# A change to a kernel

A Trainium2 kernel in raw Bass. Each change is traced through the code before it is run; then its result is given, and at the end why.

## The inputs

From the reference program:

~~~python
D_MODEL = 1024
BATCH = 1
SEQ = 1024
DEPTH = 1
D_MIX = D_MODEL
D_LRU = D_MIX // 2
LRU_BLOCKS = 8
LRU_BLOCK = D_LRU // LRU_BLOCKS
LRU_C = 8.0
CONV_W = 4
CONV_LEFT = 2
N_ATT_HEADS = 4
D_ATT = D_MIX - D_LRU
HEAD_DV = D_ATT // N_ATT_HEADS
HEAD_DK = HEAD_DV // 2
QK_W = N_ATT_HEADS * 2 * HEAD_DK
D_IN_PROJ = 2 * D_LRU + 2 * QK_W + D_ATT
SPLITS = [D_LRU, 2 * D_LRU, 2 * D_LRU + QK_W, 2 * D_LRU + 2 * QK_W]
N_BUCKETS = 32
MAX_DISTANCE = 128
Q_BLOCK = 128
N_EXPERTS = 16
EC_FACTOR = 2
D_FF_EXPERT = D_MODEL
EPS = 1e-6
D_PLE = 256
D_MIX_2 = 2 * D_MODEL
D_SSM = D_MIX_2 // 2
D_CONF = D_MIX_2 - D_SSM
SSM_HEAD_DIM = 64
SSM_HEADS = D_SSM // SSM_HEAD_DIM
SSM_GROUPS = 2
SSM_HPG = SSM_HEADS // SSM_GROUPS
SSM_STATE = 128
SSM_CONV_K = 4
CHUNK = 128
CONF_K = 31
LN_EPS = 1e-5
RMS_EPS = 1e-5
COLS = (D_SSM,
        D_SSM,
        SSM_GROUPS * SSM_STATE,
        SSM_GROUPS * SSM_STATE,
        SSM_HEADS,
        2 * D_CONF,
        D_CONF)
def setup_inputs(seed=0):
    out = dict(first_inputs(seed))
    for name, value in second_inputs(seed + 1).items():
        if name != "x":
            out[name + "_2"] = value
    return out
def setup_inputs(seed=0):
    import zlib
    import numpy as np
    out = dict(_drawn_inputs(seed))
    spreads = {}
    factors = {'lru_b_a': 2.707,
     'g_q': 8.0,
     'g_k': 8.0,
     'lambda_qk': 4.237,
     'g_attn_out': 6.791,
     'rel_bias': 4.001,
     'g_norm2': 3.363}
    for name, (base, spread) in spreads.items():
        noise = np.random.default_rng([zlib.crc32(name.encode()), seed]).standard_normal(out[name].shape)
        drawn = base * np.exp(spread * noise) if base else spread * noise
        out[name] = jnp.asarray(drawn.astype(out[name].dtype))
    for name, factor in factors.items():
        out[name] = (out[name] * factor).astype(out[name].dtype)
    return out
~~~

## The kernel

This version passes the check below. Parts that the changes do not touch are left out, as marked.

~~~python
import math
import numpy as np
import concourse.bass as bass
from concourse import mybir
from contextlib import ExitStack
F32 = mybir.dt.float32
F32R = mybir.dt.float32r
U32 = mybir.dt.uint32
ALU = mybir.AluOpType
ACT = mybir.ActivationFunctionType
AX = mybir.AxisListType
P = 128
D = 1024
S = 1024
KD = D // P
NT = S // P
HALF = 512
EPS = 1e-6
NLRU = 4
HEADS = 4
DK = 64
# ... lines 22 to 27 left out
SH = 16
HPG = 8
# ... lines 30 to 33 left out
NU = 3
# ... lines 35 to 40 left out
def program(nc, A, one_hot, out):
# ... lines 42 to 49 left out
    def cols(w, c0, n=HALF):
# ... lines 51 to 78 left out
    U_OUT2 = len(units)
# ... lines 80 to 84 left out
    with ctx:
# ... lines 86 to 88 left out
        def sem(name, kept=False):
            s = nc.alloc_semaphore(name=name)
            if not kept:
                first_block_sems.append(s)
            return s
        W_BASE = -(-nc.sbuf_base // 64) * 64
        W = sb("W", [P, NU, KD * HALF])
        ring = [W[:, s, :].rearrange("p (k n) -> p k n", k=KD) for s in range(NU)]
        ARENA = -(-nc.sbuf_base // 64) * 64
        arena = sb("arena", [P, 38 * 1024 + 64])
        def rounded(name, first, shape):
            return nc.alloc_sbuf_tensor_at(name, shape, F32R, offset=ARENA + first * 4096)
        ident = sb("ident", [P, P])
        ones = sb("ones", [P, P])
        tri = sb("tri", [P, P])
        keep = sb("keep", [P, 3 * P])
# ... lines 105 to 108 left out
        Q = ctx.enter_context(nc.psum_tensor("Q", [P, 8, HALF], F32))
        def tiles(first, count=1, width=1024):
            a = arena[:, first * 1024:first * 1024 + count * width]
            return a.rearrange("p (k n) -> p k n", k=count) if count > 1 else a
        def bank2(pair):
            return Q[:, 2 * pair:2 * pair + 2, :].rearrange("p a b -> p (a b)")
# ... lines 115 to 143 left out
        VROWS = 42
        vecs = sb("vecs", [P, 12, VROWS])
        dt_cols = small_cols(2)
        skip_col = small_cols(KD)
# ... lines 148 to 200 left out
        def home_of(u):
            if U_MOE <= u < U_IN2:
                q = (u - U_MOE) % MOE_SLOTS
                return (U_MOE + q) % NU if q < NU else q
            return (U_OUT2 + (u - U_OUT2) % 2) % NU if u >= U_OUT2 else u % NU
# ... lines 206 to 272 left out
        with nc.Block() as block:
# ... lines 274 to 282 left out
            def _(act):
# ... lines 284 to 308 left out
                for k in (2, 5, 7):
                    nc.scalar.activation(hT[:, k], hT[:, k], ACT.Identity, bias=mod_cols[:, k:k + 1],
                                         scale=mod_cols[:, KD + k:KD + k + 1])
# ... lines 312 to 410 left out
        with nc.Block() as block:
# ... lines 412 to 420 left out
            def _(pe):
# ... lines 422 to 435 left out
                for j in range(8):
                    d, m = j // 4, j % 4
                    for g in range(2):
                        n = 8 + 3 * j + g
                        pair_free(pe, n)
                        for half in range(2):
                            for q in range(2):
                                rows = slice(DK * q, DK * q + DK)
# ... lines 444 to 509 left out
            def _(act):
# ... lines 511 to 518 left out
                for j in range(8):
# ... lines 520 to 529 left out
                    c0 = NLRU * d + m
# ... lines 531 to 561 left out
        with nc.Block() as block:
# ... lines 563 to 633 left out
            def _(act):
                def part(i):
# ... lines 636 to 692 left out
        TURNS = HEADS * NT
# ... lines 694 to 702 left out
        with nc.Block() as block:
            @block.tensor
            def _(pe):
                def scores(i):
                    h, t = divmod(i, NT)
                    for j in range(2):
                        if i:
                            pe.wait_ge(max_ready, 2 * (i - 1) + j + 1)
                        rows = slice(DK * j, DK * j + DK)
# ... lines 712 to 742 left out
            def _(dve):
                def maxima(i):
                    h, t = divmod(i, NT)
                    bias = bias_all[:, h, P * (NT - 1 - t):P * (NT - 1 - t) + S]
# ... lines 747 to 866 left out
        with nc.Block() as block:
# ... lines 868 to 883 left out
            def _(pe):
                def product(n, t, w):
                    i = NT * n + t
                    if i >= 4:
                        pe.wait_ge(x2_part, i - 3)
                    for k in range(KD):
                        mixT = y_lru[:, k] if k < NLRU else att[:, k - NLRU]
                        ins = nc.tensor.matmul(Q[:, i % 4, :], mixT[:, P * t:P * t + P], w[:, k],
                                               start=k == 0, stop=k == KD - 1)
                    ins.then_inc(out_mm, 1)
# ... lines 894 to 1051 left out
        with nc.Block() as block:
# ... lines 1053 to 1064 left out
            def _(pe):
# ... lines 1066 to 1075 left out
                def product(r, j, bank, high, low):
                    pe.wait_ge(*low_level(r, j))
                    wh, wl = split_of(r, j)
                    for k in range(2):
                        kx = 2 * (j % 4) + k
                        for x, w in ((high, wh), (high, wl), (low, wh)):
                            for n in range(2):
                                ins = nc.tensor.matmul(Q[:, bank + n, :], x[:, kx], w[:, k, HALF * n:HALF * n + HALF],
                                                       start=kx == 0 and x is high and w is wh,
                                                       stop=kx == KD - 1 and x is low)
                    ins.then_inc(moe_mm, 1)
# ... lines 1087 to 1173 left out
            def _(dve):
# ... lines 1175 to 1196 left out
                def outputs(e, first=False):
                    gate = gval[:, e:e + 1] if isinstance(e, int) else gval[:, bass.ds(e, 1)]
# ... lines 1199 to 1277 left out
        with nc.Block() as block:
# ... lines 1279 to 1292 left out
            def _(act):
# ... lines 1294 to 1307 left out
                rows = [(0, A["conf_conv_w_2"][0]), (31, A["conf_conv_b_2"]), (32, A["ssm_conv_w_2"][0]),
# ... lines 1309 to 1321 left out
            def _(pe):
# ... lines 1323 to 1331 left out
                for m in range(12):
                    bank, c0 = 4 + m // 6, VROWS * (m % 6)
# ... lines 1334 to 1337 left out
            def _(dve):
# ... lines 1339 to 1344 left out
                for t in range(NT):
# ... lines 1346 to 1354 left out
                    nc.vector.scalar_tensor_tensor(xt[:, t], xt[:, t], rstd[:, t:t + 1], emb_b,
                                                   ALU.mult, ALU.add).then_inc(emb_ready, 1)
# ... lines 1357 to 1369 left out
        conf = tiles(8, KD)
        bc_conv = tiles(33, 4)
        raw = tiles(37)
        w2_high = [rounded(f"w2_high{j}", f, [P, KD, P]) for j, f in enumerate((7, 32))]
        ring_low = nc.alloc_sbuf_tensor_at("ring_low", [P, NU, KD, HALF], F32R, offset=W_BASE)
# ... lines 1375 to 1427 left out
        def split_of2(i):
            if chunks[i][0] == "dt":
                return dt_w[:], w2_high[i % 2][:, :, 0:SH], w2_high[i % 2][:, :, SH:2 * SH]
            u, c0 = chunk_of(chunks[i])
# ... lines 1432 to 1439 left out
        with nc.Block() as block:
# ... lines 1441 to 1453 left out
            def _(pe):
                for n, (kind, m) in enumerate(order):
# ... lines 1456 to 1489 left out
                    if kind == "dt":
                        high, low, rows = w2_high[i % 2][:, :, 0:SH], w2_high[i % 2][:, :, SH:2 * SH], slice(0, SH)
                    else:
                        u, c0 = chunk_of((kind, m))
                        high, low, rows = w2_high[i % 2][:], ring_low[:, u % NU, :, c0:c0 + P], slice(0, P)
# ... lines 1495 to 1503 left out
            def _(act):
# ... lines 1505 to 1508 left out
                def high_part(i):
# ... lines 1510 to 1515 left out
                    nc.scalar.activation(high, src, ACT.Copy).then_inc(split_high, 1)
                def squares():
                    act.wait_ge(in2_mm, place["mean", 0] + 1)
                    for k in range(KD):
# ... lines 1520 to 1522 left out
                        nc.scalar.activation(conf_sq[k % 2], conf[:, k], ACT.Square).then_inc(sq_ready2, 1)
                def conf_silu(k):
                    act.wait_ge(conf_scaled, k + 1)
                    nc.scalar.activation(conf[:, k], conf[:, k], ACT.Silu, bias=vecs[:, k, 38:39],
                                         scale=vecs[:, k, 37:38]).then_inc(conf_act, 1)
                nc.scalar.activation(dt_cols[:, 1:2], dt_cols[:, 1:2], ACT.Exp).then_inc(rate_ready, 1)
                for todo, what in act_list:
                    if todo == "high":
                        high_part(what)
                        if what == DT_AT + 3:
                            act.wait_ge(dt_folded, 16 * NT)
                            s_link(nc.scalar.activation(dt_e, dt_f, ACT.Abs))
                            nc.scalar.activation(dt_e, dt_e, ACT.Exp, scale=-1.0).then_inc(dt_exp, 1)
                        if what == DT_AT + 4:
                            act.wait_ge(seg_shift, 1)
                            nc.scalar.activation(dt_q, dt_q, ACT.Exp, scale=-1.0).then_inc(seg_e, 1)
# ... lines 1539 to 1575 left out
                    if kind == "dt":
                        act.wait_ge(in2_s, s_level[what])
                        for c in range(NT):
                            act.dma_start(dt_f[SH * c:SH * c + SH], dt_x[:, P * c:P * c + P]).then_inc(dt_folded, 16)
# ... lines 1580 to 1587 left out
            def _(dve):
# ... lines 1589 to 1600 left out
                def gated_value(what):
                    n, m = place[what], what[1]
                    dve.wait_ge(in2_mm, n + 1)
                    dve.wait_ge(in2_s, s_level["gate", m])
                    nc.vector.scalar_tensor_tensor(u_sb[:, m % U_HELD], bank2(n % 4), vecs[:, m, 40:41],
                                                   sig, ALU.add, ALU.mult).then_inc(in2_v, 1)
# ... lines 1607 to 1628 left out
                def low_part(i):
                    src, high, low = split_of2(i)
                    dve.wait_ge(split_high, i + 1)
                    nc.vector.tensor_tensor(low, src, high.bitcast(F32), ALU.subtract).then_inc(split_low, 1)
# ... lines 1633 to 1646 left out
                for p, what in enumerate(chunks):
# ... lines 1648 to 1656 left out
                    if what == ("value", 2):
                        dve.wait_ge(in2_mm, place["turn", 0] + 1)
                        nc.vector.tensor_copy(keep[:], Q[:, 2 * (place["turn", 0] % 4), 0:3 * P]).then_inc(in2_v, 1)
# ... lines 1660 to 1676 left out
                for k in range(KD):
                    nc.vector.scalar_tensor_tensor(conf[:, k], bank2(n % 4), -1.0 / D, conf[:, k],
                                                   ALU.mult, ALU.add).then_inc(centred, 1)
                dve.wait_ge(centred, KD)
                nc.vector.tensor_copy(mv[:, 0:1], conf[:, 0, 0:1]).then_inc(in2_v, 1)
                for m in (6, 7):
                    low_part(chunks.index(("z", m)))
                dve.wait_ge(in2_s, s_level["var", 0])
                v_link(nc.vector.reciprocal(conf_rs, conf_rs))
                for k in range(KD):
                    nc.vector.tensor_tensor(conf[:, k], conf[:, k], conf_rs, ALU.mult).then_inc(conf_scaled, 1)
                for k in range(KD):
                    dve.wait_ge(conf_act, k + 1)
                    dve.wait_ge(cg_in[k % 4], 16 * (k // 4 + 1))
                    nc.vector.tensor_tensor(conf[:, k], conf[:, k], cg_sb[k % 4], ALU.mult).then_inc(cg_used, 1)
                dve.wait_ge(cg_used, KD)
# ... lines 1693 to 1701 stand in the diff
        decayed = [tiles(2), spare[:, 0], spare2[:, 0]]
        grown = [tiles(3), spare[:, 1], spare2[:, 1]]
        x_dt = [tiles(4), spare[:, 2], spare2[:, 2]]
        state = tiles(32)
        turned = [arena[:, 37 * 1024 + 256 * j:37 * 1024 + 256 * j + 256] for j in range(2)]
        cb = arena[:, 37 * 1024 + 512:37 * 1024 + 768].rearrange("p (g n) -> p g n", g=2)
        xs_in = [sem(f"xs_in{n}") for n in range(2)]
        sel_ready, cs_in = sem("sel_ready"), sem("cs_in")
# ... lines 1710 to 1722 stand in the diff
                sync.dma_start(csT.rearrange("h (c n) -> h c n", n=P), cs_rows.rearrange("(c h) n -> h c n", h=SH))\
                    .then_inc(cs_in, 16)
                for n, cols_n in enumerate((slice(0, 2 * P), slice(2 * P, S))):
                    sync.dma_start(xs[:, :, cols_n], spill[12:20, :, cols_n].rearrange("m p n -> p m n"))\
                        .then_inc(xs_in[n], 16)
            @block.gpsimd
            def _(pool):
                g_link(nc.gpsimd.memset(sel, 1.0))
                nc.gpsimd.affine_select(out=sel, in_=sel, compare_op=ALU.is_equal, fill=0.0, base=0,
                                        pattern=[[-1, SH], [0, P]], channel_multiplier=1).then_inc(sel_ready, 1)
            @block.tensor
            def _(pe):
                def chunk(c):
                    cols_c = slice(P * c, P * c + P)
                    if c:
                        pe.wait_ge(xw_ready, 2 * c)
                        pe.wait_ge(turned_ready, c)
                        pe.wait_ge(cb_ready, c)
                    if c == 2:
                        pe.wait_ge(xs_in[1], 16)
                    for k in range(KD):
                        nc.tensor.transpose(Q[:, k // 4, P * (k % 4):P * (k % 4) + P], xs[:, k, cols_c], ident[:])
# ... lines 1745 to 1751 stand in the diff
                    c, g = divmod(i, 2)
                    if i:
                        pe.wait_ge(grown_ready, i)
                    for h in range(HPG):
                        ins = nc.tensor.matmul(Q[:, 4 + h // 4, P * (h % 4):P * (h % 4) + P], sel[:, HPG * g + h],
                                               csT[:, P * c:P * c + P], start=True, stop=True)
                    ins.then_inc(bc_mm, 1)
# ... lines 1759 to 1781 stand in the diff
                        if i:
                            pe.wait_ge(state_ready, i)
                        nc.tensor.matmul(Q[:, 7, :], turned[c % 2][:, P * g:P * g + P], x_dt[i % 3][:, HALF:],
                                         start=True, stop=True).then_inc(st_mm, 1)
# ... lines 1786 to 1790 left out
                for i in range(STEPS):
                    if i % 2 and i + 1 < STEPS:
                        chunk(i // 2 + 1)
                    if i + 1 < STEPS:
                        broadcast(i + 1)
# ... lines 1796 to 1804 stand in the diff
                        act.wait_ge(chunk_mm, c + 1)
# ... lines 1806 to 1855 stand in the diff
                    c, g = divmod(i, 2)
                    g3 = grown[i % 3].rearrange("p (h n) -> p h n", h=HPG)
                    d3 = decayed[i % 3].rearrange("p (h n) -> p h n", h=HPG)
                    dve.wait_ge(grown_ready, i + 1)
                    v_link(nc.vector.tensor_copy(decay_of(i), g3[:, :, P - 1:P]))
                    dve.wait_ge(cb_ready, c + 1)
                    nc.vector.tensor_tensor(g3, g3, over_heads(bc_conv[:, 2 + g, P * c:P * c + P]), ALU.mult)
                    dve.wait_ge(decay_ready, i + 1)
                    dve.wait_ge(xw_ready, i + 1)
                    nc.vector.tensor_tensor(d3, d3, over_heads(cb[:, g]), ALU.mult).then_inc(m_ready, 1)
                def decay_of(i):
                    return chunk_decay[:, HPG * (i % 2):HPG * (i % 2) + HPG].rearrange("p (h o) -> p h o", o=1)
                def update(i):
                    c, g = divmod(i, 2)
                    if c < NT - 1:
                        dve.wait_ge(st_mm, i + 1)
                        dve.wait_ge(y_mm, i + 1)
                        sg = state[:, HALF * g:HALF * g + HALF]
                        s3 = sg.rearrange("p (h n) -> p h n", h=HPG)
# ... lines 1875 to 1889 stand in the diff
        gated_y, ysq_ready, ysum_ready, ysum_mm, yroot_ready = (sem(n) for n in (
            "gated_y", "ysq_ready", "ysum_ready", "ysum_mm", "yroot_ready"))
# ... lines 1892 to 1898 stand in the diff
        p_sb = tiles(8, NT, 256)
        pT = tiles(10, 2)
        w_ple = tiles(12, 2)
        ln2_g, ln2_b = tiles(14), tiles(15)
        gate_sb = [tiles(32), tiles(33)]
        res_in = [sem(f"res_in{j}") for j in range(2)]
# ... lines 1905 to 1911 stand in the diff
        p_tr, pT_ready = sem("p_tr"), sem("pT_ready")
# ... lines 1913 to 1922 stand in the diff
            used_at[U_PLE + n] = (gate_mm, NT * (n + 1))
        def tile_cols(t):
            return slice(P * t, P * t + P)
        def root_2(act, t):
            act.wait_ge(var2, t + 1)
            nc.scalar.activation(rstd[:, t:t + 1], mv[:, 1:2], ACT.Sqrt, bias=eps5_col).then_inc(root2_, 1)
        with nc.Block() as block:
            @block.sync
            def _(sync):
# ... lines 1932 to 1934 left out
                for dst, v in ((b_out, A["b_out_2"][0]), (ln1_g, A["ln1_g_2"][0])):
# ... lines 1936 to 1939 left out
                for t in (0, 4):
                    sync.dma_start(res[:, t:t + 3], rows_of[:, t:t + 3]).then_inc(res_in[0], 16)
                sync.wait_ge(ysum_mm, 1)
                for t in (3, 7):
                    sync.dma_start(res[:, t], rows_of[:, t]).then_inc(res_in[1], 16)
                sync.wait_ge(res_scaled, NT)
                sync.dma_start(ln1_b, bc_row(A["ln1_b_2"][0], D)).then_inc(ln1_b_in, 16)
                send_units(sync, U_OUT2 + 4)
                sync.dma_start(p_sb, A["p_2"][0, 0].rearrange("(t p) q -> p t q", p=P)).then_inc(p_in, 16)
                sync.dma_start(w_ple, A["w_ple_proj_2"][0].rearrange("(k p) n -> p k n", p=P)).then_inc(tail_in, 16)
                for dst, v in ((ln2_g, A["ln2_g_2"][0]), (ln2_b, A["ln2_b_2"][0])):
                    sync.dma_start(dst, bc_row(v, D)).then_inc(tail_in, 16)
                send_units(sync, U_END)
                for t in range(NT):
                    sync.wait_ge(out_ready, t + 1)
                    sync.dma_start(out[0, P * t:P * t + P], res[:, t]).then_inc(out_stored, 16)
# ... lines 1956 to 1962 stand in the diff
                        pool.wait_ge(unit_high_ready, KD * s + k + 1)
                        nc.gpsimd.tensor_tensor(low, src, high, ALU.subtract).then_inc(unit_low_ready, 1)
            @block.tensor
            def _(pe):
                def product(s, t, bank, high, low, first=0, end=KD):
# ... lines 1968 to 1974 stand in the diff
                                                   stop=k == end - 1 and x is low)
                    return ins
                def turn_h1(t):
                    pe.wait_ge(h1_ready, t + 1)
                    if t >= 2:
                        pe.wait_ge(h1T_low_ready, t - 1)
                    for k in range(KD):
                        ins = nc.tensor.transpose(Q[:, 2 * (t % 2) + k // 4, P * (k % 4):P * (k % 4) + P],
                                                  res[:, t, P * k:P * k + P], ident[:])
                    ins.then_inc(h1_tr, 1)
# ... lines 1985 to 1991 left out
                for s in range(2):
                    for t in range(NT):
                        i = NT * s + t
                        if s == 0:
                            pe.wait_ge(conf_low_ready, t + 1)
                        if i >= CONF_BANKS:
                            pe.wait_ge(res_part, i - CONF_BANKS + 1)
# ... lines 1999 to 2040 stand in the diff
                    u = U_OUT2 + s
                    slot = home_of(u)
                    act.wait_ge(w_ready[slot], unit_level(u))
                    if s >= 2:
                        act.wait_ge(*used_at[u - 2])
                    if s in (2, 3):
                        for k in range(KD):
                            ins = nc.scalar.activation(ring[slot][:, k], ring[slot][:, k], ACT.Copy,
                                                       scale=vecs[:, k, 39:40])
                        s_link(ins)
                    for k in range(KD):
                        nc.scalar.activation(unit_high[s % 2][:, k], ring[slot][:, k], ACT.Copy)\
                            .then_inc(unit_high_ready, 1)
                def y_high_part(t):
                    act.wait_ge(out2_mm, NT + t + 1)
                    nc.scalar.activation(y_high[:, :, tile_cols(t)], y_ssm[:, :, tile_cols(t)], ACT.Copy)\
                        .then_inc(y_high_ready, 1)
                def h1_high_part(t):
                    act.wait_ge(h1_tr, t + 1)
                    nc.scalar.activation(h1T_high[:, :, tile_cols(t)],
                                         bank2(t % 2).rearrange("p (k n) -> p k n", k=KD), ACT.Copy)\
                        .then_inc(h1T_high_ready, 1)
                unit_high_part(0)
                for b in range(KD):
                    act.wait_ge(gated_y, b + 1)
                    nc.scalar.activation(z_sb[:, b], y_ssm[:, b], ACT.Square).then_inc(ysq_ready, 1)
                unit_high_part(1)
                act.wait_ge(ysum_mm, 1)
                nc.scalar.activation(y_rs, Q[:, 7, 0:2 * NT], ACT.Sqrt, bias=eps5_col, scale=1.0 / HALF)\
                    .then_inc(yroot_ready, 1)
                unit_high_part(2)
                for t in range(NT):
                    y_high_part(t)
                unit_high_part(3)
# ... lines 2075 to 2096 stand in the diff
            @block.vector
            def _(dve):
                def normed(t, g, b, var, root, ready):
                    norm_stats(t, res[:, t])
                    nc.vector.tensor_copy(mx[:, 0:1], mv[:, 0:1]).then_inc(var, 1)
                    dve.wait_ge(root, t + 1)
                    dve.wait_ge(var, t + 1)
                    v_link(nc.vector.reciprocal(rstd[:, t:t + 1], rstd[:, t:t + 1]))
                    v_link(nc.vector.scalar_tensor_tensor(res[:, t], res[:, t], mv[:, 0:1], g, ALU.subtract, ALU.mult))
# ... lines 2106 to 2111 stand in the diff
                        .then_inc(conf_low_ready, 1)
                def gate_y(b):
                    dve.wait_ge(z_in[b // 4], 16)
                    nc.vector.tensor_tensor(y_ssm[:, b], y_ssm[:, b], z_sb[:, b], ALU.mult).then_inc(gated_y, 1)
                def square_sum(g):
                    for j in range(3):
                        dve.wait_ge(ysq_ready, 4 * g + 4)
                        ins = nc.vector.tensor_tensor(z_sb[:, 4 * g + 3], z_sb[:, 4 * g + 3], z_sb[:, 4 * g + j], ALU.add)
# ... lines 2120 to 2122 left out
                def y_low_part(t):
                    dve.wait_ge(y_high_ready, t + 1)
                    nc.vector.tensor_tensor(y_low[:, :, tile_cols(t)], y_ssm[:, :, tile_cols(t)],
                                            y_high[:, :, tile_cols(t)].bitcast(F32), ALU.subtract).then_inc(y_low_ready, 1)
                def h1_low_part(t):
                    dve.wait_ge(h1T_high_ready, t + 1)
                    nc.vector.tensor_tensor(h1T_low[:, :, tile_cols(t)],
# ... lines 2130 to 2147 stand in the diff
                    for t in range(NT):
                        i, half = NT * s + t, slice(HALF * s, HALF * s + HALF)
                        if s == 0:
                            dve.wait_ge(res_in[t % 4 // 3], 32)
                            nc.vector.scalar_tensor_tensor(res[:, t], res[:, t], ALPHA, b_out, ALU.mult, ALU.add)\
                                .then_inc(res_scaled, 1)
                            dve.wait_ge(res_scaled, t + 1)
                        dve.wait_ge(out2_mm, i + 1)
                        nc.vector.tensor_tensor(res[:, t, half], res[:, t, half], Q[:, i % CONF_BANKS, :], ALU.add)\
                            .then_inc(res_part, 1)
                        if s == 1 and t:
                            y_low_part(t - 1)
                    if s == 0:
                        dve.wait_ge(yroot_ready, 1)
# ... lines 2162 to 2185 stand in the diff
                    for t in range(NT):
                        i, half = NT * n + t, slice(HALF * n, HALF * n + HALF)
# ... lines 2188 to 2194 stand in the diff
                        if n == 1:
                            dve.wait_ge(ple_read, i + 1)
                            if t == 0:
                                dve.wait_ge(tail_in, 48)
                            normed(t, ln2_g, ln2_b, var2, root2_, out_ready)
# ... lines 2200 to 2205 left out
def kernel(**inputs):
# ... lines 2207 to 2221 left out
~~~

## The check

Each version is built for the chip and then run in the instruction-level simulator with its race detector on. The run must end, and the outputs must be finite and agree with the reference within bounds. A version can fail by a data race, a semaphore race, a deadlock, NaN or inf, wrong values, a read of memory that it has not written, or a refusal by the build. The simulator fills memory that was never written with NaN and refuses most reads of bytes that still belong to an earlier tile.

## Change 1, to the kernel above

~~~diff
--- before.py
+++ after.py
@@ -1693,9 +1693,10 @@
         STEPS = 2 * NT
         xs = tiles(24, KD)
         y_ssm = xs
-        conf_high = rounded("conf_high", 16, [P, KD, S])
-        skip_diag = tiles(7).rearrange("p (k n) -> p k n", k=KD)
-        skip_ready = sem("skip_ready")
+        Y_BANKS = (6, 3)
+        conf_high, conf_low = rounded("conf_high", 16, [P, KD, S]), rounded("conf_low", 8, [P, KD, S])
+        conf_high_ready, conf_low_ready = sem("conf_high_ready"), sem("conf_low_ready")
+        relu_ready = sem("relu_ready")
         csT = tiles(6)[0:SH]
         sel = arena[0:SH, 0:SH * P].rearrange("p (h n) -> p h n", h=SH)
         spare, spare2 = (W[:, (U_OUT2 + j) % NU, :].rearrange("p (j n) -> p j n", j=4) for j in (2, 1))
@@ -1710,13 +1711,10 @@
         chunk_mm, bc_mm, y_mm, st_mm = sem("chunk_mm"), sem("bc_mm"), sem("y_mm"), sem("st_mm")
         turned_ready, grown_ready, decay_ready, y_out = (sem(n) for n in ("turned_ready", "grown_ready",
                                                                           "decay_ready", "y_out"))
-        cb_ready, seg_ready, xw_ready, m_ready, state_ready = (sem(n) for n in (
-            "cb_ready", "seg_ready", "xw_ready", "m_ready", "state_ready"))
-        def evac_y(act, i):
+        cb_ready, xw_ready, m_ready, state_ready = (sem(n) for n in ("cb_ready", "xw_ready", "m_ready", "state_ready"))
+        def segment_cols(j, i):
             c, g = divmod(i, 2)
-            act.wait_ge(y_mm, i + 1)
-            nc.scalar.activation(y_ssm[:, 4 * g:4 * g + 4, P * c:P * c + P],
-                                 Q[:, 6, :].rearrange("p (m n) -> p m n", m=4), ACT.Copy).then_inc(y_out, 1)
+            return keep[:, P * j + SH * c + HPG * g:P * j + SH * c + HPG * g + HPG]
         with nc.Block() as block:
             @block.sync
             def _(sync):
@@ -1745,7 +1743,7 @@
                     for g in range(2):
                         nc.tensor.transpose(Q[:, 2, P * g:P * g + P], bc_conv[:, g, cols_c], ident[:])
                     for g in range(2):
-                        ins = nc.tensor.matmul(Q[:, 3, P * g:P * g + P], bc_conv[:, g, cols_c],
+                        ins = nc.tensor.matmul(Q[:, 2, 2 * P + P * g:3 * P + P * g], bc_conv[:, g, cols_c],
                                                bc_conv[:, 2 + g, cols_c], start=True, stop=True)
                     ins.then_inc(chunk_mm, 1)
                 def broadcast(i):
@@ -1759,23 +1757,18 @@
                 def outputs(i):
                     c, g = divmod(i, 2)
                     pe.wait_ge(m_ready, i + 1)
-                    if i:
-                        pe.wait_ge(y_out, i)
+                    if i >= 2:
+                        pe.wait_ge(y_out, i - 1)
                     if c:
                         pe.wait_ge(state_ready, i - 1)
-                    if i == 0:
-                        pe.wait_ge(skip_ready, 1)
+                    bank = Y_BANKS[i % 2]
                     for h in range(HPG):
-                        if h % 2 == 0:
-                            m = h // 2
-                            nc.tensor.matmul(Q[:, 6, P * m:P * m + P], skip_diag[:, 4 * g + m],
-                                             xs[:, 4 * g + m, P * c:P * c + P], start=True, stop=False)
                         rows, c0 = slice(DK * (h % 2), DK * (h % 2) + DK), P * (h // 2)
                         hs = slice(DK * h, DK * h + DK)
-                        ins = nc.tensor.matmul(Q[rows, 6, c0:c0 + P], x_dt[i % 3][:, hs],
-                                               decayed[i % 3][:, P * h:P * h + P], start=False, stop=c == 0)
+                        ins = nc.tensor.matmul(Q[rows, bank, c0:c0 + P], x_dt[i % 3][:, hs],
+                                               decayed[i % 3][:, P * h:P * h + P], start=True, stop=c == 0)
                         if c:
-                            ins = nc.tensor.matmul(Q[rows, 6, c0:c0 + P], state[:, HALF * g + DK * h:HALF * g + DK * h + DK],
+                            ins = nc.tensor.matmul(Q[rows, bank, c0:c0 + P], state[:, HALF * g + DK * h:HALF * g + DK * h + DK],
                                                    grown[i % 3][:, P * h:P * h + P], start=False, stop=True)
                     ins.then_inc(y_mm, 1)
                     if c < NT - 1:
@@ -1796,9 +1789,6 @@
                     outputs(i)
             @block.scalar
             def _(act):
-                for b in range(KD):
-                    ins = nc.scalar.activation(skip_diag[:, b], ident[:], ACT.Copy, scale=skip_col[:, b:b + 1])
-                ins.then_inc(skip_ready, 1)
                 for i in range(STEPS):
                     c, g = divmod(i, 2)
                     if g == 0:
@@ -1806,50 +1796,57 @@
                         if c >= 2:
                             act.wait_ge(st_mm, 2 * (c - 1))
                         nc.scalar.activation(turned[c % 2], Q[:, 2, 0:256], ACT.Copy).then_inc(turned_ready, 1)
-                    act.wait_ge(seg_ready, i + 1)
+                    act.wait_ge(bc_mm, i + 1)
                     if i >= 3:
                         act.wait_ge(y_mm, i - 2)
+                    cs_col = segment_cols(1, i)
+                    for h in range(HPG):
+                        ins = nc.scalar.activation(decayed[i % 3][:, P * h:P * h + P],
+                                                   Q[:, 4 + h // 4, P * (h % 4):P * (h % 4) + P],
+                                                   ACT.Relu, bias=cs_col[:, h:h + 1], scale=-1.0)
+                    ins.then_inc(relu_ready, 1)
                     nc.scalar.activation(grown[i % 3], bank2(2), ACT.Exp).then_inc(grown_ready, 1)
-                    nc.scalar.activation(decayed[i % 3], decayed[i % 3], ACT.Exp).then_inc(decay_ready, 1)
-                    if i:
-                        evac_y(act, i - 1)
+                    act.wait_ge(relu_ready, i + 1)
+                    nc.scalar.activation(decayed[i % 3], decayed[i % 3], ACT.Exp, scale=-1.0).then_inc(decay_ready, 1)
                     if g:
                         cols_c = slice(P * c, P * c + P)
-                        nc.scalar.activation(conf_high[:, :, cols_c], conf[:, :, cols_c], ACT.Copy)
-                evac_y(act, STEPS - 1)
+                        nc.scalar.activation(conf_high[:, :, cols_c], conf[:, :, cols_c], ACT.Copy)\
+                            .then_inc(conf_high_ready, 1)
             @block.vector
             def _(dve):
                 v_link(nc.vector.memset(state, 0.0))
                 def over_heads(a):
                     return a.rearrange("p (o n) -> p o n", o=1).broadcast_to((P, HPG, P))
-                def segments(i):
+                def inputs(i):
                     c, g = divmod(i, 2)
-                    dt_col, cs_col, w_col = (keep[:, P * j + SH * c + HPG * g:P * j + SH * c + HPG * g + HPG]
-                                             for j in range(3))
-                    if g == 0:
-                        dve.wait_ge(chunk_mm, c + 1)
-                        dve.wait_ge(turned_ready, c + 1)
-                    dve.wait_ge(bc_mm, i + 1)
+                    dve.wait_ge(chunk_mm, c + 1)
                     if i >= 3:
                         dve.wait_ge(y_mm, i - 2)
-                    for h in range(HPG):
-                        ins = nc.vector.tensor_scalar(decayed[i % 3][:, P * h:P * h + P],
-                                                      Q[:, 4 + h // 4, P * (h % 4):P * (h % 4) + P],
-                                                      cs_col[:, h:h + 1], 0.0, ALU.subtract, ALU.min)
-                    ins.then_inc(seg_ready, 1)
+                        dve.wait_ge(st_mm, i - 2)
                     xg = Q[:, g, :].rearrange("p (h n) -> p h n", h=HPG)
-                    if i >= 3:
-                        dve.wait_ge(st_mm, i - 2)
-                    for j, per_col in enumerate((dt_col, w_col)):
+                    for j, part in enumerate((0, 2)):
                         dst = x_dt[i % 3][:, HALF * j:HALF * j + HALF].rearrange("p (h n) -> p h n", h=HPG)
-                        per_head = per_col.rearrange("p (h o) -> p h o", o=1)
+                        per_head = segment_cols(part, i).rearrange("p (h o) -> p h o", o=1)
                         ins = nc.vector.tensor_tensor(dst, xg, per_head.broadcast_to((P, HPG, DK)), ALU.mult)
                     ins.then_inc(xw_ready, 1)
+                def evac_y(i):
+                    c, g = divmod(i, 2)
+                    dve.wait_ge(y_mm, i + 1)
+                    for m in range(4):
+                        b, cols_c = 4 * g + m, slice(P * c, P * c + P)
+                        ins = nc.vector.scalar_tensor_tensor(y_ssm[:, b, cols_c], xs[:, b, cols_c], skip_col[:, b:b + 1],
+                                                             Q[:, Y_BANKS[i % 2], P * m:P * m + P], ALU.mult, ALU.add)
+                    ins.then_inc(y_out, 1)
+                def conf_low_part(t):
+                    dve.wait_ge(conf_high_ready, t + 1)
+                    nc.vector.tensor_tensor(conf_low[:, :, P * t:P * t + P], conf[:, :, P * t:P * t + P],
+                                            conf_high[:, :, P * t:P * t + P].bitcast(F32), ALU.subtract)\
+                        .then_inc(conf_low_ready, 1)
                 def chunk_cb(c):
                     if c:
                         dve.wait_ge(m_ready, 2 * c)
                     dve.wait_ge(chunk_mm, c + 1)
-                    nc.vector.tensor_tensor(cb, Q[:, 3, 0:256].rearrange("p (g n) -> p g n", g=2),
+                    nc.vector.tensor_tensor(cb, Q[:, 2, 2 * P:4 * P].rearrange("p (g n) -> p g n", g=2),
                                             tri[:].rearrange("p (o n) -> p o n", o=1).broadcast_to((P, 2, P)),
                                             ALU.mult).then_inc(cb_ready, 1)
                 def weighted(i):
@@ -1875,15 +1872,18 @@
                         v_link(nc.vector.tensor_tensor(s3, s3, decay_of(i).broadcast_to((P, HPG, DK)), ALU.mult))
                         nc.vector.tensor_tensor(sg, sg, Q[:, 7, :], ALU.add).then_inc(state_ready, 1)
                         dve.wait_ge(state_ready, i + 1)
-                segments(0)
+                inputs(0)
                 for i in range(STEPS):
                     if i % 2 == 0:
                         chunk_cb(i // 2)
                     weighted(i)
                     if i:
+                        evac_y(i - 1)
                         update(i - 1)
                     if i + 1 < STEPS:
-                        segments(i + 1)
+                        inputs(i + 1)
+                conf_low_part(0)
+                evac_y(STEPS - 1)
         z_sb = tiles(0, KD)
         y_high, y_low = rounded("y_high", 16, [P, KD, S]), rounded("y_low", 24, [P, KD, S])
         z_in = [sem(f"z_in{g}") for g in range(2)]
@@ -1892,7 +1892,6 @@
         y_high_ready, y_low_ready, y_scaled = sem("y_high_ready"), sem("y_low_ready"), sem("y_scaled")
         y_rs = rsm[:, 0:2 * NT]
         res = tiles(0, NT)
-        conf_low = rounded("conf_low", 8, [P, KD, S])
         h1T_high, h1T_low = rounded("h1T_high", 16, [P, KD, S]), rounded("h1T_low", 24, [P, KD, S])
         unit_high = [rounded("unit_high", 34, [P, KD, HALF])[:], ring_low[:, (U_OUT2 + 2) % NU]]
         b_out, ln1_g, ln1_b = tiles(32), tiles(33), tiles(32)
@@ -1905,7 +1904,7 @@
         rows_in, p_in, tail_in = sem("rows_in"), sem("p_in"), sem("tail_in")
         res_scaled, ln1_b_in = sem("res_scaled"), sem("ln1_b_in")
         unit_high_ready, unit_low_ready = sem("unit_high_ready"), sem("unit_low_ready")
-        conf_low_ready = sem("conf_low_ready")
+        first_low_ready = sem("first_low_ready")
         out2_mm, res_part = sem("out2_mm"), sem("res_part")
         var1, root1, h1_ready, h1_tr = sem("var1"), sem("root1"), sem("h1_ready"), sem("h1_tr")
         h1T_high_ready, h1T_low_ready = sem("h1T_high_ready"), sem("h1T_low_ready")
@@ -1913,10 +1912,14 @@
         gate_mm, ple_mm, gate_ready, ple_read = (sem(n) for n in ("gate_mm", "ple_mm", "gate_ready", "ple_read"))
         ple_mult = sem("ple_mult")
         var2, root2_, out_ready, out_stored = sem("var2"), sem("root2_"), sem("out_ready"), sem("out_stored")
-        TURN_LAG = 3
         CONF_BANKS = 7
-        PARTS = 2 * NT + 4 * NT
-        out2_level = [NT, 2 * NT, 4 * NT, 6 * NT]
+        N_LAG = 3
+        y_order = [(s, t) for q in range(NT + N_LAG) for s, t in ((2, q), (3, q - N_LAG)) if 0 <= t < NT]
+        LEAVE = 2 * NT
+        PARTS = LEAVE + 2 * len(y_order)
+        out2_level = [NT, LEAVE] + [LEAVE + 2 * y_order.index((s, NT - 1)) + 2 for s in (2, 3)]
+        TURNS = {1: 0, 2: 1, 3: 2, 4: 3, 6: 4}
+        LATE = (5, 6, 7)
         for s in range(4):
             used_at[U_OUT2 + s] = (out2_mm, out2_level[s])
         for n in range(2):
@@ -1956,7 +1959,7 @@
                 sync.wait_ge(out_stored, 16 * NT)
             @block.gpsimd
             def _(pool):
-                for s in range(6):
+                for s in range(1, 6):
                     slot = home_of(U_OUT2 + s)
                     for k in range(KD):
                         src, low, high = ring[slot][:, k], ring_low[:, slot, k], unit_high[s % 2][:, k].bitcast(F32)
@@ -1968,7 +1971,7 @@
                     w_high, w_low = unit_high[s % 2], ring_low[:, home_of(U_OUT2 + s)]
                     for k in range(first, end):
                         if t == 0:
-                            pe.wait_ge(unit_low_ready, KD * s + k + 1)
+                            pe.wait_ge(*((unit_low_ready, KD * (s - 1) + k + 1) if s else (first_low_ready, k + 1)))
                         for x, w in ((high, w_high), (high, w_low), (low, w_high)):
                             ins = nc.tensor.matmul(Q[:, bank, :], x[:, k, tile_cols(t)], w[:, k],
                                                    start=k == first and x is high and w is w_high,
@@ -1999,42 +2002,52 @@
                         product(s, t, i % CONF_BANKS, conf_high, conf_low).then_inc(out2_mm, 1)
                         if i == 5:
                             square_sums()
-                for s in range(2, 4):
-                    for t in range(NT):
-                        if s == 2:
-                            pe.wait_ge(y_low_ready, t + 1)
-                        for g in range(2):
-                            j = 2 * NT * (s - 2) + 2 * t + g
-                            pe.wait_ge(res_part, 2 * NT if j < 4 else 2 * NT + j - 3)
-                            product(s, t, 4 + j % 4, y_high, y_low, 4 * g, 4 * g + 4).then_inc(out2_mm, 1)
-                        if s == 3 and t >= TURN_LAG:
-                            turn_h1(t - TURN_LAG)
-                for t in range(NT - TURN_LAG, NT - 1):
-                    turn_h1(t)
+                for i, (s, t) in enumerate(y_order):
+                    if s == 2:
+                        pe.wait_ge(y_low_ready, t + 1)
+                    for g in range(2):
+                        j = 2 * i + g
+                        pe.wait_ge(res_part, LEAVE if j < 4 else LEAVE + j - 3)
+                        product(s, t, 4 + j % 4, y_high, y_low, 4 * g, 4 * g + 4).then_inc(out2_mm, 1)
+                    if s == 3 and t in TURNS:
+                        turn_h1(TURNS[t])
+                def gate(i):
+                    n, t = divmod(i, NT)
+                    if i < 4:
+                        pe.wait_ge(res_part, PARTS - 3 + i)
+                    else:
+                        pe.wait_ge(gate_ready, i - 3)
+                    if n == 0:
+                        pe.wait_ge(h1T_low_ready, t + 1)
+                    product(4 + n, t, 4 + i % 4, h1T_high, h1T_low).then_inc(gate_mm, 1)
+                def ple(i):
+                    n, t = divmod(i, NT)
+                    if i >= 4:
+                        pe.wait_ge(ple_read, i - 3)
+                    for k in range(2):
+                        ins = nc.tensor.matmul(Q[:, i % 4, :], pT[:, k, P * t:P * t + P],
+                                               w_ple[:, k, HALF * n:HALF * n + HALF], start=k == 0, stop=k == 1)
+                    ins.then_inc(ple_mm, 1)
+                for i in range(4):
+                    gate(i)
+                    if i < len(LATE):
+                        turn_h1(LATE[i])
                 pe.wait_ge(p_in, 16)
-                pe.wait_ge(res_part, PARTS)
+                pe.wait_ge(h1T_low_ready, NT)
                 for j in range(2):
                     for t in range(NT):
-                        ins = nc.tensor.transpose(Q[:, 4 + 2 * j + t // 4, P * (t % 4):P * (t % 4) + P],
+                        ins = nc.tensor.transpose(Q[:, 2 * j + t // 4, P * (t % 4):P * (t % 4) + P],
                                                   p_sb[:, t, P * j:P * j + P], ident[:])
                 ins.then_inc(p_tr, 1)
-                turn_h1(NT - 1)
-                pe.wait_ge(h1T_low_ready, NT)
-                for n in range(2):
-                    for t in range(NT):
-                        i = NT * n + t
-                        if i >= 4:
-                            pe.wait_ge(gate_ready, i - 3)
-                        product(4 + n, t, i % 4, h1T_high, h1T_low).then_inc(gate_mm, 1)
-                        if i == 0:
-                            pe.wait_ge(tail_in, 48)
-                            pe.wait_ge(pT_ready, 2)
-                        if i >= 4:
-                            pe.wait_ge(ple_read, i - 3)
-                        for k in range(2):
-                            ins = nc.tensor.matmul(Q[:, 4 + i % 4, :], pT[:, k, P * t:P * t + P],
-                                                   w_ple[:, k, HALF * n:HALF * n + HALF], start=k == 0, stop=k == 1)
-                        ins.then_inc(ple_mm, 1)
+                gate(4)
+                pe.wait_ge(tail_in, 48)
+                pe.wait_ge(pT_ready, 2)
+                for i in range(4):
+                    ple(i)
+                for i in range(4, 2 * NT):
+                    if i > 4:
+                        gate(i)
+                    ple(i)
             @block.scalar
             def _(act):
                 def unit_high_part(s):
@@ -2075,22 +2088,23 @@
                 for t in range(NT):
                     act.wait_ge(var1, t + 1)
                     nc.scalar.activation(rstd[:, t:t + 1], mv[:, 1:2], ACT.Sqrt, bias=eps5_col).then_inc(root1, 1)
-                    if t >= TURN_LAG:
-                        h1_high_part(t - TURN_LAG)
-                    if t == TURN_LAG:
+                    if t in TURNS:
+                        h1_high_part(TURNS[t])
+                    if t == 5:
                         unit_high_part(4)
-                for t in range(NT - TURN_LAG, NT):
+                for t in LATE:
                     h1_high_part(t)
-                act.wait_ge(p_tr, 1)
-                for j in range(2):
-                    nc.scalar.activation(pT[:, j], bank2(2 + j), ACT.Copy).then_inc(pT_ready, 1)
                 for i in range(2 * NT):
+                    if i == 2:
+                        act.wait_ge(p_tr, 1)
+                        for j in range(2):
+                            nc.scalar.activation(pT[:, j], bank2(j), ACT.Copy).then_inc(pT_ready, 1)
                     if i == NT // 2:
                         unit_high_part(5)
                     act.wait_ge(gate_mm, i + 1)
                     if i >= 2:
                         act.wait_ge(ple_read, i - 1)
-                    nc.scalar.activation(gate_sb[i % 2][:, 0:HALF], Q[:, i % 4, :], ACT.Sigmoid).then_inc(gate_ready, 1)
+                    nc.scalar.activation(gate_sb[i % 2][:, 0:HALF], Q[:, 4 + i % 4, :], ACT.Sigmoid).then_inc(gate_ready, 1)
                     if i > NT:
                         root_2(act, i - NT - 1)
                 root_2(act, NT - 1)
@@ -2106,6 +2120,11 @@
                     nc.vector.scalar_tensor_tensor(res[:, t], res[:, t], rstd[:, t:t + 1], b, ALU.mult, ALU.add)\
                         .then_inc(ready, 1)
                     dve.wait_ge(ready, t + 1)
+                def first_low(k):
+                    dve.wait_ge(unit_high_ready, k + 1)
+                    slot = home_of(U_OUT2)
+                    nc.vector.tensor_tensor(ring_low[:, slot, k], ring[slot][:, k], unit_high[0][:, k].bitcast(F32),
+                                            ALU.subtract).then_inc(first_low_ready, 1)
                 def conf_low_part(t):
                     nc.vector.tensor_tensor(conf_low[:, :, tile_cols(t)], conf[:, :, tile_cols(t)],
                                             conf_high[:, :, tile_cols(t)].bitcast(F32), ALU.subtract)\
@@ -2130,18 +2149,22 @@
                                             bank2(t % 2).rearrange("p (k n) -> p k n", k=KD),
                                             h1T_high[:, :, tile_cols(t)].bitcast(F32), ALU.subtract)\
                         .then_inc(h1T_low_ready, 1)
-                for t in range(2):
-                    conf_low_part(t)
+                for k in range(4):
+                    first_low(k)
+                conf_low_part(1)
+                for k in range(4, KD):
+                    first_low(k)
+                conf_low_part(2)
                 for b in range(4):
                     gate_y(b)
-                conf_low_part(2)
+                conf_low_part(3)
                 for b in range(4, KD):
                     gate_y(b)
-                conf_low_part(3)
+                conf_low_part(4)
                 square_sum(0)
-                conf_low_part(4)
+                conf_low_part(5)
                 square_sum(1)
-                for t in range(5, NT):
+                for t in range(6, NT):
                     conf_low_part(t)
                 dve.wait_ge(rows_in, 32)
                 for s in range(2):
@@ -2162,24 +2185,23 @@
                         nc.vector.reciprocal(y_rs, y_rs).then_inc(y_scaled, 1)
                 y_low_part(NT - 1)
                 dve.wait_ge(y_scaled, 1)
-                for s in range(2, 4):
-                    for t in range(NT):
-                        half = slice(HALF * (s - 2), HALF * (s - 2) + HALF)
-                        for g in range(2):
-                            j = 2 * NT * (s - 2) + 2 * t + g
-                            dve.wait_ge(out2_mm, 2 * NT + j + 1)
-                            dve.wait_ge(res_part, NT + t + 1 if j < 2 * NT and g == 0 else 2 * NT + j - (g == 0) * 2 * NT)
-                            nc.vector.scalar_tensor_tensor(res[:, t, half], Q[:, 4 + j % 4, :],
-                                                           y_rs[:, NT * g + t:NT * g + t + 1], res[:, t, half],
-                                                           ALU.mult, ALU.add).then_inc(res_part, 1)
-                        if s == 3:
-                            dve.wait_ge(res_part, 2 * NT + j + 1)
-                            if t == 0:
-                                dve.wait_ge(ln1_b_in, 16)
-                            normed(t, ln1_g, ln1_b, var1, root1, h1_ready)
-                            if t >= TURN_LAG:
-                                h1_low_part(t - TURN_LAG)
-                for t in range(NT - TURN_LAG, NT):
+                for i, (s, t) in enumerate(y_order):
+                    half = slice(HALF * (s - 2), HALF * (s - 2) + HALF)
+                    for g in range(2):
+                        j = 2 * i + g
+                        dve.wait_ge(out2_mm, LEAVE + j + 1)
+                        dve.wait_ge(res_part, LEAVE + j if g else NT * (s - 2) + t + 1)
+                        nc.vector.scalar_tensor_tensor(res[:, t, half], Q[:, 4 + j % 4, :],
+                                                       y_rs[:, NT * g + t:NT * g + t + 1], res[:, t, half],
+                                                       ALU.mult, ALU.add).then_inc(res_part, 1)
+                    if s == 3:
+                        dve.wait_ge(res_part, LEAVE + j + 1)
+                        if t == 0:
+                            dve.wait_ge(ln1_b_in, 16)
+                        normed(t, ln1_g, ln1_b, var1, root1, h1_ready)
+                        if t in TURNS:
+                            h1_low_part(TURNS[t])
+                for t in LATE:
                     h1_low_part(t)
                 dve.wait_ge(h1_tr, NT)
                 for n in range(2):
@@ -2188,7 +2210,7 @@
                         g = gate_sb[i % 2][:, 0:HALF]
                         dve.wait_ge(gate_ready, i + 1)
                         dve.wait_ge(ple_mm, i + 1)
-                        nc.vector.tensor_tensor(g, g, Q[:, 4 + i % 4, :], ALU.mult).then_inc(ple_mult, 1)
+                        nc.vector.tensor_tensor(g, g, Q[:, i % 4, :], ALU.mult).then_inc(ple_mult, 1)
                         dve.wait_ge(ple_mult, i + 1)
                         nc.vector.scalar_tensor_tensor(res[:, t, half], res[:, t, half], ALPHA, g, ALU.mult, ALU.add)\
                             .then_inc(ple_read, 1)
~~~

### Trace

1. The hunks, in order.
 - Setup: `Y_BANKS = (6, 3)`; `conf_low` and its semaphore are declared earlier; `relu_ready` is new; `skip_diag`, `skip_ready` and `seg_ready` go.
 - `evac_y` leaves ACT, and `segment_cols` slices `keep`.
 - `chunk`: the CB product moves from bank 3 to bank 2, columns 256:512.
 - `outputs`: Y alternates between banks 6 and 3, the skip product goes, and the first matmul per head is `start=True`.
 - ACT: Relu from banks 4 and 5, then two Exps, and `conf_high_ready`.
 - DVE: `segments` becomes `inputs`; `evac_y`, `conf_low_part(0)` and the bank 2 read of `chunk_cb` are new.
 - Last block: `first_low`, Pool from s=1, `y_order`, `TURNS`, `LATE`, gate banks 4 to 7, PLE banks 0 to 3.

2. Do the Y groups accumulate correctly? For each h the decayed product starts, and for c>0 the state product follows at once with `start=False`. The Trainium skill (PSUM) says that a first matmul clears bits over the bank and the written quadrants, not the data. The next head's start clears only finished groups. At c=0 no second product exists. Skip is now `xs * skip_col + Q` with b=4g+m, the same value as before. Closed.

3. Are the Y banks reused safely? At i=0 and 1 there is no wait, and banks 6 and 3 are fresh. At i=2, `y_out >= 1` covers `evac_y(0)`; at i=15, `y_out >= 14` covers `evac_y(13)`. DVE runs `evac_y(i-1)` after `weighted(i)`, needing `y_mm >= i`, which PE reached one step earlier. No cycle. `y_ssm` is xs in place: chunk c was transposed before `y_mm`, and chunk c+1 uses other columns.

4. Is the Relu form legal and ordered? cs−Q clipped at 0, then Exp with scale −1, equals the old exp(min(Q−cs,0)). `keep` was filled in an earlier block. `relu_ready >= i+1` precedes the second Exp. Slot i%3 is rewritten after `y_mm >= i-2`; `broadcast(i)` waits for `grown_ready >= i`, which stands after the Relus on ACT, a strict FIFO engine. Closed.

5. `inputs(i)`: for i=3 it waits for `y_mm` and `st_mm` at 1; for i=15 both at 13, and `st_mm` ends at 14. `chunk(c+1)` on PE at i=2c+1 needs `xw_ready` 2c+2, supplied by `inputs(2c+1)` on DVE at step 2c. No deadlock.

6. The removed block carried `dve.wait_ge(turned_ready, c + 1)`. Does PE still see `turned` before the state product? It waits for `m_ready`, DVE there waited for `grown_ready >= i+1`, and `turned` stands earlier on ACT. That use closes.

7. What else did that wait order? ACT at g=0 waits for `chunk_mm >= c+1` and reads `Q[:, 2, 0:256]`. DVE in `chunk_cb(c)` waits for `m_ready >= 2c` and `chunk_mm >= c+1`, then reads `Q[:, 2, 2 * P:4 * P]`. Formerly the second read was bank 3. For c=0: both engines are released by `chunk_mm` 1; DVE does `inputs(0)`, which waits for nothing from ACT, then reads bank 2. For c=3: ACT reads after `chunk_mm` 4 and `st_mm` 4; DVE reads after `m_ready` 6 and `chunk_mm` 4. Neither involves `turned_ready` 4. Only PE's next chunk waits for both (`turned_ready`, `cb_ready`), so the pair has no edge in either direction. Same bank, all four quadrants, two engines.

8. Does disjointness of columns or both being reads excuse it? The Trainium skill (PSUM) says that ScalarE and VectorE on one bank and quadrant at once raise a collision, reads against reads included and at disjoint columns too. The fault depends on overlap in time: `inputs` puts two 512-element operations in front at c=0, so ACT's 256-element copy may end first. It is possible, not certain on each schedule.

9. `y_order`: (3,0) has index 4, (2,7) index 11, (3,4) 12, (3,7) 15. `out2_level` is 8, 16, 40, 48 and PARTS 48. Unit 2 and 3 highs sit in `unit_high[0]` and `[1]`, lows in two ring slots, so interleaving is possible. `unit_high_part(4)` waits for 40, past the last s=2 product.

10. Turns: turn 0 follows (3,1), needing `h1_ready` 1 from `normed(0)`. Turn 2 at (3,3) needs low 1, produced at DVE (3,1). Turn 4 at (3,6) needs low 3, produced at (3,3). Turn 7 in `LATE` needs low 6, made by DVE's `LATE` 5 from turn 5. Each resolves. `h1T_high` overwrites y columns τ only after (3,τ).

11. Gate banks: gate(0) in bank 4 waits for `res_part` 45, the evacuation of j=28. P transposes into banks 0 to 3 wait for low 8; PLE waits for `pT_ready` 2. gate(4) needs `gate_ready` 1, and ACT at i=0 needs only `gate_mm` 1. `gate_sb[0]` overlays `ln1_b`, but ACT has passed `h1_tr` 8, hence `normed(7)`. Closed.

12. `first_low` runs k=0..7 on DVE after `unit_high_ready` k+1; Pool starts at s=1 with count 9; PE waits for 8(s−1)+k+1. `conf_low_ready` counts tiles 0 to 7 in order, the first from the previous block, after `conf_high_ready` 1. Closed.

13. Weighing: counts, reuse and deadlock paths close. What remains is the unordered ACT and DVE pair on bank 2, newly made by moving CB there and dropping the `turned_ready` wait. The forecast is a bank conflict; the doubt is whether the check counts two reads without actual overlap.

Verdict before the run: it fails with a data race (chance of passing: 46 in 100).

### Result

The version failed with a data race.

~~~text
PsumBankConflict: PSUM bank conflict (core 0): Activation READ(Q) and the earlier DVE READ(Q) both use PSUM bank 2, partitions 0-31, and nothing orders them: the earlier instruction is DVE instruction #1362 and engine Activation is only synchronized with DVE instructions through #1358.
Prior Instruction I-10381 : DVE TensorTensor wait:S[chunk_mm]>=1 out=[dt.float32@arena_set+38400:[[38976, 128], [1, 256]]] in=[dt.float32@Q_set+1280:[[4096, 128], [1, 256]], dt.float32@tri_set:[[128, 128], [0, 2], [1, 128]]] op=AluOpType.mult  update:S[cb_ready]++1
Current Instruction I-10139 : ACT Activation wait:S[chunk_mm]>=1 out=[dt.float32@arena_set+37888:[[38976, 128], [1, 256]]] in=[dt.float32@Q_set+1024:[[4096, 128], [1, 256]], 0, 1, 0] func=ActivationFunctionType.Copy  update:S[turned_ready]++1
~~~

## Trying a fix

Step 7 already found this fault: DVE #1362, the `cb_ready` product on columns 256:512, and the ACT copy raising `turned_ready` both wait only for `chunk_mm` 1 and read bank 2. The repair needs one edge between them; `chunk_cb` regains the dropped `turned_ready` wait, leaving the moved product in place.

~~~diff
--- before.py
+++ after.py
@@ -1847,4 +1847,5 @@
                         dve.wait_ge(m_ready, 2 * c)
                     dve.wait_ge(chunk_mm, c + 1)
+                    dve.wait_ge(turned_ready, c + 1)
                     nc.vector.tensor_tensor(cb, Q[:, 2, 2 * P:4 * P].rearrange("p (g n) -> p g n", g=2),
                                             tri[:].rearrange("p (o n) -> p o n", o=1).broadcast_to((P, 2, P)),
~~~

At every c, DVE now reads bank 2 after the ACT copy; the next copy follows `chunk_mm` c+2, which PE raises only after `cb_ready` c+1. ACT reaches copy c on `st_mm` 2(c-1), which rests on DVE steps before 2c, so no cycle forms. Sixteen steps and eight copies match the counts. The risk is a second fault in the rewritten last block or the left-out lines; the printed waits there appear to close. Chance of passing: 77 in 100.

The patched version passed the check.

The pass confirms that one edge from the ACT copy to `chunk_cb` removes the conflict without a deadlock in the simulator; the patched version was not run on a chip. The patch cures the fault and keeps CB in bank 2. The dropped wait had stood in `segments`, not in `chunk_cb`, so the patch puts it in a new place rather than restoring a line there. It fixes one order for two reads that must not overlap. An ACT wait for `cb_ready` before the copy would be another place; it was not run. No hunk of the change was tested alone.

## Why change 1 failed

The Trainium skill's PSUM page decides the case: accesses by two engines to one bank and quadrant must be ordered, reads against reads and disjoint columns included. Before the change CB stood in bank 3, and `segments` waited for `turned_ready` ahead of `chunk_cb`. By that page a chip raises `PSUM_COLLISION` and mostly returns wrong data where such reads overlap in time; whether they overlap here was not run.

The trace in hindsight. The forecast was right, though its chance of 46 in 100 left the matter almost open. Step 7 decided it by asking what else the removed wait had ordered, and step 8 supplied the rule. The result settles the doubt of step 13: the checker counts two reads, and it judges by missing order rather than by measured overlap, so what step 8 called possible on the chip is reported anyway. The pass of the patched version agrees, in the simulator, with the closures of steps 2 to 6 and 9 to 12. Steps 5 and 7 lean on left-out lines just before PE's loop for the first chunk and broadcast.

To carry over. When a product is moved into a PSUM bank that another engine reads, or a block with a wait is removed, check that every pair of engines on that bank and quadrant is still ordered, two reads of different columns included.
